# A change to a kernel

A Trainium2 kernel in raw Bass. Each change is traced through the code before it is run; then its result is given, and at the end why.

## The inputs

From the reference program:

~~~python
D_MODEL = 1024
BATCH = 1
SEQ = 512
DEPTH = 2
CHUNK = 64
N_A_LAYERS = DEPTH // 2
N_B_LAYERS = DEPTH - N_A_LAYERS
MLA_HEADS = 8
Q_LORA = 384
KV_LORA = 256
NOPE_DIM = 128
ROPE_DIM = 64
V_DIM = 128
ROPE_THETA = 10000.0
Q_BLOCK = 128
B_HEADS = 16
B_HEAD_DIM = 64
LEFT_CHUNKS = 8
BAND = (LEFT_CHUNKS + 1) * CHUNK
MAX_REL = 256
REL_TABLE = MAX_REL + CHUNK
D_FF = -(-8 * D_MODEL // (3 * 256)) * 256
EPS = 1e-6
DEPTH_2 = 1
N_HEADS = 8
HEAD_DIM = 64
N_KV_GROUPS = 2
HEADS_PER_GROUP = N_HEADS // N_KV_GROUPS
ATTN_WIDTH = N_HEADS * HEAD_DIM
KV_WIDTH = N_KV_GROUPS * HEAD_DIM
CMP_BLOCK = 32
CMP_STRIDE = 16
CMP_HIDDEN = 128
SEL_BLOCK = 64
SEL_TOP = 16
WINDOW = 512
Q_CHUNK = 64
FORCE_BONUS = 1.0e4
NEG_INF = -1.0e30
CONV_CH = 512
CONV_WIDTH = 31
FFN_DIM = 2816
FFN_CONV_WIDTH = 3
NORM_EPS = 1e-6
IN_SIZES = (ATTN_WIDTH, KV_WIDTH, KV_WIDTH, KV_WIDTH, KV_WIDTH, KV_WIDTH, KV_WIDTH,
            3 * N_HEADS, 2 * CONV_CH, 2 * D_MODEL)
N_IN = sum(IN_SIZES)
def setup_inputs(seed=0):
    out = dict(first_inputs(seed))
    for name, value in second_inputs(seed + 1).items():
        if name != "x":
            out[name + "_2"] = value
    return out
def setup_inputs(seed=0):
    import zlib
    import numpy as np
    out = dict(_drawn_inputs(seed))
    spreads = {}
    factors = {'norm1_g_2': 4.783,
     'cmp_pe_k_2': 8.0,
     'cmp_pe_v_2': 7.585,
     'cmp_k_w1_2': 5.377,
     'cmp_k_w2_2': 5.47,
     'conv_dw_b_2': 8.0,
     'conv_ln_g_2': 5.845,
     'conv_ln_b_2': 22.098,
     'norm2_g_2': 2.827,
     'ffn_dw_b_2': 7.447}
    for name, (base, spread) in spreads.items():
        noise = np.random.default_rng([zlib.crc32(name.encode()), seed]).standard_normal(out[name].shape)
        drawn = base * np.exp(spread * noise) if base else spread * noise
        out[name] = __import__('jax').numpy.asarray(drawn.astype(out[name].dtype))
    for name, factor in factors.items():
        out[name] = (out[name] * factor).astype(out[name].dtype)
    return out
~~~

## The kernel

This version passes the check below. Parts that the changes do not touch are left out, as marked.

~~~python
import numpy as np
import concourse.bass as bass
from concourse import mybir
from concourse.alu_op_type import AluOpType as ALU
F32 = mybir.dt.float32
F32R = mybir.dt.float32r
I32 = mybir.dt.int32
ACT = mybir.ActivationFunctionType
AX = mybir.AxisListType
P = 128
T = 512
D = 1024
KD = D // P
# ... lines 14 to 16 left out
HEADS_A, NOPE, ROPE = 8, 128, 64
PAIRS_B = 8
PAIRS_C = 4
QT = T // P
# ... lines 21 to 31 left out
    at = 0
# ... lines 33 to 111 left out
    at, where = 0, {}
# ... lines 113 to 127 left out
        at, n = CONST_AT[name]
# ... lines 129 to 147 left out
class Signal:
    def __init__(self, nc, name, unit=1):
        self.sem, self.unit, self.value, self.after, self.known = nc.alloc_semaphore(name), unit, 0, {}, False
    def done(self, *keys):
        self.value += self.unit
        for key in keys:
            self.after[key] = self.value
        return self.sem, self.unit
    def at(self, key):
        return self.sem, self.after[key] if self.known else 1
# ... lines 158 to 160 left out
    def wait_ge(self, sem, value):
        return self
    def then_inc(self, sem, value):
        return self
# ... lines 165 to 168 left out
def build(nc, x_in, pos_in, stream, gains_in, consts_in, rel_in, w1_in, out):
    n_units = weight_units(None)[0]
    KB = 1024
# ... lines 172 to 174 left out
    HH, HL = X + 16 * KB, X + 32 * KB
    WR = X + 48 * KB
    Y = WR + 24 * KB
    R = Y + 16 * KB
    C = R + 88 * KB
    x = sb("x", [P, KD, T], X)
    hh = sb("hh", [P, KD, T], HH, F32R)
    hl = sb("hl", [P, KD, T], HL, F32R)
# ... lines 183 to 205 left out
    h2h = sb("h2h", [P, KD, T], R2, F32R)
    h2l = sb("h2l", [P, KD, T], R2 + 16 * KB, F32R)
    R3 = R2 + 32 * KB
    qB = [sb(f"qB{b}", [P, T], R3 + 2 * KB * b) for b in range(2)]
    kB = [sb(f"kB{b}", [P, T], R3 + 4 * KB + 2 * KB * b) for b in range(2)]
    vB = [sb(f"vB{b}", [P, QT, P], R3 + 8 * KB + 2 * KB * b) for b in range(2)]
    probsB = [sb(f"probsB{j}", [P, 1280], R3 + 12 * KB + 5 * KB * j) for j in range(2)]
    PTB = [sb(f"PTB{h}", [P, 1280], Y + 5 * KB * h) for h in range(2)]
    vtmpB = sb("vtmpB", [P, T], Y + 10 * KB)
# ... lines 215 to 227 left out
    tmp = [sb(f"tmp{j}", [P, T], C + 2 * KB * j) for j in range(8)]
    rs = [sb(f"rs{j}", [P, T], C + 16 * KB + 2 * KB * ((j + 2) % 3)) for j in range(3)]
# ... lines 230 to 246 left out
    bank = [nc.alloc_psum_tensor(f"bank{j}", [P, T], F32) for j in range(8)]
# ... lines 248 to 252 left out
    ident, ones = cc("ident"), cc("ones")
# ... lines 254 to 263 left out
    proj, summed = Signal(nc, "projected"), Signal(nc, "summed")
    scored, turned, mixed = Signal(nc, "scored"), Signal(nc, "transposed"), Signal(nc, "mixed")
    high, squared, expd = Signal(nc, "high_part"), Signal(nc, "squared"), Signal(nc, "exponent")
    spread, made = Signal(nc, "transposed_copied"), Signal(nc, "function_applied")
    evicted, low, stats = Signal(nc, "evicted"), Signal(nc, "low_part"), Signal(nc, "statistic")
    first_low = Signal(nc, "first_weight_low")
    normed, joined, formed = Signal(nc, "normalised"), Signal(nc, "joined"), Signal(nc, "vector_formed")
    every = raw_in + x_got + bias_got + w1_got + [
        gains_got, consts_got, later_gains_got, later_consts_got, first_low, pos_got, mask_got, rel_got, rel_put, bias_put, out_put, w_hi, w_lo, proj, summed, scored,
        turned, mixed, high, squared, expd, spread, made, evicted, low, stats, normed, joined, formed]
# ... lines 274 to 283 stand in the diff
            slot.append(slot[last_in[j]] if j in last_in else
                        (sb(f"own_hi{u}", [P, 1024], at, F32R), sb(f"own_lo{u}", [P, 1024], at + 4 * KB, F32R)))
        else:
            j = min((0, 1), key=lambda i: last_in.get(i, -1))
            slot.append((whi[j], wlo[j]))
        before.append(last_in.get(j))
# ... lines 290 to 296 stand in the diff
                e.wait_ge(*proj.at(("qB", PAIRS_B - 1)))
            elif i == 5:
                e.wait_ge(*high.at(("A", NA - 1, 1)))
# ... lines 300 to 310 left out
    def round_unit(e):
        u = turn["act"]
        turn["act"] += 1
        if u >= n_units:
            return
        e.wait_ge(*raw_in[u % 2].at(u))
        if before[u] is not None:
            e.wait_ge(*proj.at(("unit", before[u])))
        own_slot_free(e, u)
        e.activation(slot[u][0][:, :], raw[u % 2][:, :], ACT.Copy).then_inc(*w_hi.done(u))
# ... lines 321 to 329 left out
    def next_unit(e):
        u = turn["pe"]
        turn["pe"] += 1
        low_done(e, u)
        return u
# ... lines 335 to 339 left out
    def project(e, bk, hb, lb, key, ks=KD, between={}):
        u = next_unit(e)
        for k in range(ks):
            if k in between:
                between[k]()
            mm = product(e, u, k, bank[bk][:, :], hb[:, k, :], lb[:, k, :], k == 0, k == ks - 1)
        mm.then_inc(*proj.done(key, ("unit", u)))
# ... lines 347 to 395 left out
    def pe_transposes(e, n, tiles, pb, banks=(5, 6)):
        for t in tiles:
            b = turn_bank("turn_pe", banks)
            e.wait_ge(*normed.at((n, t)))
            if ("copied", b) in turn:
                e.wait_ge(*spread.at(turn["copied", b]))
            for k in range(t + 1):
                mm = e.transpose(bank[b][:, k * P:(k + 1) * P], pb[:, PO[t] + k * P:PO[t] + (k + 1) * P], ident)
            mm.then_inc(*turned.done((n, t)))
            turn["copied", b] = (n, t)
    def act_spread(e, n, tiles, banks=(5, 6)):
        for t in tiles:
            b = turn_bank("turn_act", banks)
            e.wait_ge(*turned.at((n, t)))
            e.activation(PT[:, 0:t + 1, t * P:(t + 1) * P], bank[b][:, 0:W(t)].rearrange("p (k c) -> p k c", c=P),
                         ACT.Copy).then_inc(*spread.done((n, t)))
    def pe_times_v(e, n, vf, r0, r1, first=True, last=True):
        e.wait_ge(*spread.at((n, ORDER[-1])))
# ... lines 414 to 417 left out
    def pe_token_major(e, n, src, banks=(5, 6)):
        b = turn_bank("turn_pe", banks)
        e.wait_ge(*evicted.at(n))
        if ("copied", b) in turn:
            e.wait_ge(*spread.at(turn["copied", b]))
        for t in range(QT):
            mm = e.transpose(bank[b][:, t * P:(t + 1) * P], src[:, t * P:(t + 1) * P], ident)
        mm.then_inc(*turned.done(n))
        turn["copied", b] = n
    def act_token_major(e, n, dst, banks=(5, 6)):
        b = turn_bank("turn_act", banks)
        e.wait_ge(*turned.at(n))
        e.activation(dst[:, :, :], bank[b][:, :].rearrange("p (k c) -> p k c", c=P), ACT.Copy).then_inc(*spread.done(n))
    def dve_scale(e, bk, r, dst, key):
        e.tensor_tensor(dst, bank[bk][:, :], r[:, :], ALU.mult).then_inc(*evicted.done(key))
    def act_square(e, dst, src, key):
        e.activation(dst[:, :], src, ACT.Square).then_inc(*squared.done(key))
    def pe_sum(e, bk, src, first, last, key):
        e.matmul(bank[bk][:, :], ones, src, start=first, stop=last).then_inc(*summed.done(key))
# ... lines 437 to 445 left out
    def dve_low(e, lo, src, gain, hi, key):
        e.wait_ge(*high.at(key))
        e.scalar_tensor_tensor(lo, src, gain, hi.bitcast(F32), ALU.mult, ALU.subtract).then_inc(*low.done(key))
# ... lines 449 to 455 left out
    def dve_table(e, n):
# ... lines 457 to 464 left out
        elif n in (2, 9):
            op = e.tensor_scalar(kk_[:, :], ang[:, :], float(1.0 / TWO_PI), 0.0 if n == 2 else 0.25, ALU.mult, ALU.add)
        elif n in (3, 10):
            op = e.tensor_scalar(kk_[:, :], kk_[:, :], MAGIC, None, ALU.add)
        elif n in (4, 11):
            op = e.tensor_scalar(kk_[:, :], kk_[:, :], -MAGIC, None, ALU.add)
        elif n in (5, 12):
            op = e.scalar_tensor_tensor(r[:, :], kk_[:, :], -c1, ang[:, :], ALU.mult, ALU.add)
        elif n in (6, 13):
            op = e.scalar_tensor_tensor(r[:, :], kk_[:, :], -c2, r[:, :], ALU.mult, ALU.add)
        elif n in (7, 14):
            op = e.scalar_tensor_tensor(r[:, :], kk_[:, :], -c3, r[:, :], ALU.mult, ALU.add)
        elif n == 8:
            op = e.tensor_scalar(r[:, :], r[:, :], PI32, -PI32, ALU.min, ALU.max)
        elif n == 15:
            e.tensor_scalar(r[:, :], r[:, :], float(np.pi / 2), None, ALU.add).then_inc(*formed.done("quarter"))
            e.wait_ge(*formed.at("quarter"))
            op = e.tensor_scalar(r[:, :], r[:, :], PI32, -PI32, ALU.min, ALU.max)
        op.then_inc(*formed.done(("table", n)))
    LAT = {0: "q", 1: "q", 2: "q", 3: "kv", 4: "kv"}
# ... lines 485 to 490 stand in the diff
    def latents_pe(e):
        e.wait_ge(*formed.at("warm"))
        for _ in range(16):
            e.matmul(bank[4][:, 0:P], tmp[3][:, 0:P], tmp[3][:, 0:P], start=True, stop=True)
        u = next_unit(e)
        for k in range(KD + 1):
            if k < KD:
                e.wait_ge(*high.at(("pre0", k)))
                e.matmul(bank[5][:, :], slot[u][0][:, k * P:(k + 1) * P], hh[:, k, :], start=k == 0, stop=False)
                e.matmul(bank[5][:, :], slot[u][1][:, k * P:(k + 1) * P], hh[:, k, :], start=False, stop=False)
            if k:
                e.wait_ge(*low.at(("pre0", k - 1)))
                mm = e.matmul(bank[5][:, :], slot[u][0][:, (k - 1) * P:k * P], hl[:, k - 1, :], start=False, stop=k == KD)
        mm.then_inc(*proj.done("kr", ("unit", u)))
# ... lines 505 to 511 stand in the diff
            6: lambda: spread_tokens_pe(e, 0, "q", 36)})
    def latent_root_act(e, name):
        if name == "x":
# ... lines 515 to 520 left out
    def latent_inverse_act(e, name):
        e.wait_ge(*summed.at((name, "inverse")))
        e.activation(rs[("x", "q", "kv").index(name)][:, :], bank[R_BANK[name]][:, :], ACT.Copy).then_inc(*made.done((name, "inv")))
    def latent_act(e, m):
        g = gg("gq", m) if m < 3 else gg("gkv", m - 3)
        e.wait_ge(*proj.at(("a", m)))
        e.activation(cqh[:, m, :], bank[m][:, :], ACT.Copy, scale=g).then_inc(*high.done(("a", m)))
# ... lines 528 to 530 left out
    def latents_act(e):
# ... lines 532 to 534 left out
        round_unit(e)
        e.wait_ge(*gains_got.at(0))
        e.wait_ge(*consts_got.at(0))
        for k in range(KD):
            if k == 4:
                round_unit(e)
            if k in X_PIECES:
                e.wait_ge(*x_got[X_PIECES.index(k)].at(0))
            e.activation(hh[:, k, :], x[:, k, :], ACT.Copy, scale=gg("pre0", k)).then_inc(*high.done(("pre0", k)))
# ... lines 544 to 550 stand in the diff
        e.activation(sinT[:, :], rr[:, :], ACT.Sin).then_inc(*made.done("sin"))
        round_unit(e)
        latent_act(e, 1)
        e.wait_ge(*formed.at(("table", 15)))
        e.activation(cosT[:, :], rr_cos[:, :], ACT.Sin).then_inc(*made.done("cos"))
        latent_root_act(e, "x")
        round_unit(e)
# ... lines 558 to 561 left out
        round_unit(e)
# ... lines 563 to 567 left out
    def latent_low_dve(e, m):
        e.wait_ge(*squared.at(("a", m)))
        e.scalar_tensor_tensor(cql[:, m, :], bank[m][:, :], gg("gq", m) if m < 3 else gg("gkv", m - 3),
                               cqh[:, m, :].bitcast(F32), ALU.mult, ALU.subtract).then_inc(*low.done(("a", m)))
# ... lines 572 to 586 left out
    def latents_dve(e):
# ... lines 588 to 590 left out
        e.wait_ge(*consts_got.at(0))
        for k in range(KD):
            if k == 4:
                first_low_dve(e, 1)
# ... lines 595 to 601 stand in the diff
        latent_low_dve(e, 0)
        for n in tables:
            dve_table(e, n)
        latent_low_dve(e, 1)
# ... lines 606 to 618 left out
        dve_scale(e, 5, rs[0], tmp[6][:, :], "kr")
# ... lines 620 to 629 left out
    NA = HEADS_A // 2
    def rope_act(e, key, src):
        for a in range(4):
            b = a ^ 1
            e.activation(swapA[32 * a:32 * a + 32, :], src[32 * b:32 * b + 32, :], ACT.Copy).then_inc(*made.done((key, "swap", a)))
    def rope_dve(e, key, src, dst, between=None):
# ... lines 636 to 644 left out
    def mla_output_pe(e, u, at, p, which, i):
        name, c0, n, j = UNIT_A[which][i]
        if name == "q1" and p:
            e.wait_ge(*stats.at(((("A", p - 1), 1), "min", 1)))
        if (name, p) == ("q0", 0):
            e.wait_ge(*evicted.at("kr"))
            e.wait_ge(*low.at(("a", 2)))
        if (name, p) == ("k0", 0):
            e.wait_ge(*low.at(("a", 4)))
        if BEFORE_A[name] in ("v0", "v1"):
            if p:
                e.wait_ge(*spread.at((BEFORE_A[name], p - 1)))
# ... lines 657 to 660 left out
        mm.then_inc(*(proj.done((name, p), ("unit", u)) if i == len(UNIT_A[which]) - 1 else proj.done((name, p))))
# ... lines 662 to 668 left out
    def mla_values_pe(e, p, i):
# ... lines 670 to 673 left out
        mm.then_inc(*turned.done((f"v{i}", p)))
    def mla_values_act(e, p):
        if p >= 2:
            e.wait_ge(*mixed.at(("A", p - 2, 1)))
        for i in range(2):
            e.wait_ge(*turned.at((f"v{i}", p)))
            e.activation(vA[p % 2][i][:, :, :], bank[6 - i][:, :].rearrange("p (k c) -> p k c", c=P), ACT.Copy)\
                .then_inc(*spread.done((f"v{i}", p)))
# ... lines 682 to 687 left out
    def mla_evict_dve(e, p, name):
        e.wait_ge(*proj.at((name, p)))
        if name == "q0" and p >= 2:
            e.wait_ge(*scored.at((("A", p - 2), 1, 3)))
        if name in ("v0", "v1") and p:
            e.wait_ge(*turned.at((name, p - 1)))
# ... lines 694 to 697 left out
    def mla_scores_pe(e, p):
        b = p % 2
        e.wait_ge(*formed.at(("rope", p)))
        for part, rotary in enumerate((((0, 0), (1, 0), (0, 2), (1, 2)), ((0, 1), (1, 1), (0, 3), (1, 3)))):
            opened = set()
            if part:
                e.wait_ge(*spread.at(("v0", p)))
            if part and p:
                e.wait_ge(*low.at(("A", p - 1, 1)))
# ... lines 707 to 712 left out
            for h, t in sorted(rotary, key=lambda ht: (ht[1] == 3, ht)):
                bk, c = SPOT_A[h, t]
                e.matmul(bank[bk][:, c:c + W(t)], qn[b][h][:, t * P:(t + 1) * P], kn[b][h][:, 0:W(t)],
                         start=False, stop=True, skip_group_check=True).then_inc(*scored.done((("A", p), h, t)))
    def mla_mins_dve(e, p):
        if p:
            e.wait_ge(*turned.at((("A", p - 1), 1, 2)))
# ... lines 720 to 722 left out
        for h, t in ((0, 0), (0, 2), (1, 0), (1, 2), (0, 1), (1, 1), (0, 3), (1, 3)):
            bk, c = SPOT_A[h, t]
            st, pb = 16 * h, probsA[h]
            e.wait_ge(*scored.at((("A", p), h, t if t else 2)))
            e.tensor_tensor_reduce(out=pb[:, PO[t]:PO[t] + W(t)], in0=bank[bk][:, c:c + W(t)], in1=maskA[:, T - W(t):T],
                                   scale=-SCALE_A, scalar=HUGE, op0=ALU.add, op1=ALU.min,
                                   accum_out=stat[:, st + t:st + t + 1]).then_inc(*stats.done(((("A", p), h), "min", t)))
    def mla_exp_act(e, p):
        for h in range(2):
            if p:
                e.wait_ge(*stats.at(((("A", p - 1), h), "inv")))
        for h, t in ((0, 0), (0, 2), (1, 0), (1, 2), (0, 1), (1, 1), (0, 3), (1, 3)):
            st, r = 16 * h, probsA[h][:, PO[t]:PO[t] + W(t)]
            e.wait_ge(*stats.at(((("A", p), h), "min", t)))
            e.activation(r, r, ACT.Exp, scale=-1.0, bias=stat[:, st + t:st + t + 1],
                         accum_out=stat[:, st + 4 + t:st + 5 + t]).then_inc(*expd.done(((("A", p), h), t)))
    def mla_transposes_pe(e, p, h):
        if h == 0:
            e.wait_ge(*stats.at(((("A", p), 1), "min", 3)))
        for i, parts in enumerate(TURNED):
            if (h, i) == (1, 2):
                e.wait_ge(*spread.at((("A", p), 0, 2)))
            for k, c in parts:
                bk = (2 * h, 2 * h + 1, 4)[i]
                for t in range(k, QT):
                    e.wait_ge(*normed.at(((("A", p), h), t)))
                    mm = e.transpose(bank[bk][:, c + (t - k) * P:c + (t - k + 1) * P],
                                     probsA[h][:, PO[t] + k * P:PO[t] + (k + 1) * P], ident)
            mm.then_inc(*turned.done((("A", p), h, i)))
    def mla_spread_act(e, p, h):
        for i, (at, w) in enumerate(((0, 512), (512, 512), (1024, 256))):
            e.wait_ge(*turned.at((("A", p), h, i)))
            e.activation(PTB[h][:, at:at + w], bank[(2 * h, 2 * h + 1, 4)[i]][:, 0:w], ACT.Copy)\
                .then_inc(*spread.done((("A", p), h, i)))
    MIXED_IN = (7, 1)
    def mla_times_v_pe(e, p, h):
        e.wait_ge(*spread.at((("A", p), h, 2)))
        if p == 0:
            e.wait_ge(*spread.at(("v1", 0)))
        for k in range(QT):
            mm = e.matmul(bank[MIXED_IN[h]][:, k * P:T], vA[p % 2][h][:, k, :], PTB[h][:, PT_AT[k]:PT_AT[k] + T - k * P],
                          start=k == 0, stop=k == QT - 1)
        mm.then_inc(*mixed.done(("A", p, h)))
    def mla_out_act(e, p, h):
        e.wait_ge(*mixed.at(("A", p, h)))
        e.activation(oh[:, 2 * p + h, :], bank[MIXED_IN[h]][:, :], ACT.Copy).then_inc(*high.done(("A", p, h)))
    def mla_out_dve(e, p, h):
        e.wait_ge(*high.at(("A", p, h)))
        e.tensor_tensor(ol[:, 2 * p + h, :], bank[MIXED_IN[h]][:, :], oh[:, 2 * p + h, :].bitcast(F32), ALU.subtract)\
            .then_inc(*low.done(("A", p, h)))
    def mla_pe(e):
# ... lines 774 to 777 left out
        u, at = mla_unit_pe(e, 1, 0, (0,))
        spread_tokens_pe(e, 1, "kv", 40)
# ... lines 780 to 783 left out
        for p in range(NA):
            more = p + 1 < NA
            mla_scores_pe(e, p)
            if more:
                mla_unit_pe(e, 0, p + 1)
                mla_unit_pe(e, 1, p + 1)
# ... lines 790 to 795 stand in the diff
                u, at = mla_unit_pe(e, 2, p + 1, (0,))
            mla_transposes_pe(e, p, 1)
            if more:
                mla_unit_pe(e, 2, p + 1, (1, 2), u, at)
# ... lines 800 to 811 stand in the diff
        latent_act(e, 4)
        latent_root_act(e, "kv")
        round_unit(e)
# ... lines 815 to 817 left out
        round_unit(e)
        e.wait_ge(*later_gains_got.at(0))
        round_unit(e)
        mla_values_act(e, 0)
        e.wait_ge(*rel_put.at(0))
        shifted = bass.AP(tensor=rel_dram.tensor, offset=P - 1, ap=[[640, 16], [-1, P], [1, T]])
# ... lines 824 to 831 stand in the diff
            mla_spread_act(e, p, 0)
            if more:
                mla_rope_act(e, p + 1)
                round_unit(e)
            mla_spread_act(e, p, 1)
# ... lines 837 to 845 stand in the diff
        latent_low_dve(e, 4)
        latent_square_dve(e, 4)
        latent_mean_dve(e, "kv", KVL)
# ... lines 849 to 857 left out
        mla_evict_dve(e, 0, "v1")
        for p in range(NA):
            more = p + 1 < NA
            mla_mins_dve(e, p)
            if more:
                mla_evict_dve(e, p + 1, "q0")
            dve_normalise(e, (("A", p), 0), probsA[0], 0)
            if more:
# ... lines 866 to 876 left out
    def out_blocks_pe(e, u, m, ks):
        for k in ks:
            mm = product(e, u, k, bank[OUT_BANK[m]][:, :], oh[:, k, :], ol[:, k, :], k == 0, k == KD - 1)
        return mm
# ... lines 881 to 888 left out
    def spread_tokens_pe(e, bk, key, col):
        e.wait_ge(*stats.at((key, "tokens")))
        for t in range(QT):
            mm = e.matmul(bank[bk][:, t * P:(t + 1) * P], stat[:, col + t:col + t + 1].to_broadcast([P, P]), ident,
                          start=True, stop=True)
        mm.then_inc(*summed.done((key, "inverse")))
    def add_square(e, key, m, through):
        e.wait_ge(*squared.at((key, m)))
        if m > 1:
            e.wait_ge(*formed.at((key, "sq", m - 1)))
        e.tensor_tensor(tmp[7][:, :], tmp[7][:, :], through[m % len(through)][:, :], ALU.add).then_inc(*formed.done((key, "sq", m)))
    def square_tile(e, key, m, src, through):
        if m > len(through):
            e.wait_ge(*formed.at((key, "sq", m - len(through))))
        act_square(e, through[m % len(through)] if m else tmp[7], src, (key, m))
    def token_root_pe(e, key, spare, sums):
# ... lines 905 to 910 left out
        spread_tokens_pe(e, 7, key, 12)
# ... lines 912 to 915 left out
        e.wait_ge(*summed.at((key, "tokens")))
        e.activation(stat[:, 12:16], bank[sums][:, 0:QT], ACT.Sqrt, scale=1.0 / D, bias=cc("eps"))\
            .then_inc(*made.done((key, "root")))
# ... lines 919 to 932 stand in the diff
            out_blocks_pe(e, u, m, range(KD)).then_inc(*proj.done((key, m), ("unit", u)))
# ... lines 934 to 940 stand in the diff
            square_tile(e, key, m, y[:, m, :], bank[2:4])
            if m == KD - 3:
                root_table_act(e, key)
        e.wait_ge(*proj.at((key, KD - 1)))
        act_square(e, tmp[0], bank[(KD - 1) % 2][:, :], (key, KD - 1))
        round_unit(e)
        token_root_act(e, key, 7)
    def out_dve(e, key):
        for m in range(KD):
            if m == KD - 1:
                add_square(e, key, m - 1, bank[2:4])
            e.wait_ge(*(squared.at((key, m)) if m == KD - 1 else proj.at((key, m))))
            e.tensor_copy(y[:, m, :], bank[OUT_BANK[m]][:, :]).then_inc(*evicted.done((key, m)))
            if 2 <= m < KD - 1:
                add_square(e, key, m - 1, bank[2:4])
        token_root_dve(e, key)
    def join_pe(e, key, outs):
        us = [next_unit(e) for _ in outs]
        def of_high(k, i):
            bk, out_key, second = outs[i]
            wh, wl = (w[:, k * P:(k + 1) * P] for w in slot[us[i]])
# ... lines 962 to 965 left out
        def of_low(k, i):
            bk, out_key, second = outs[i]
            e.wait_ge(*low.at((key, "second", k) if second else (key, k)))
            mm = e.matmul(bank[bk][:, :], slot[us[i]][0][:, k * P:(k + 1) * P], (h2l if second else hl)[:, k, :],
                          start=False, stop=k == KD - 1)
            if k == KD - 1:
                mm.then_inc(*proj.done(out_key, ("unit", us[i])))
# ... lines 973 to 984 left out
    def project_and_root_pe(e, bk, hb, lb, out_key, key):
# ... lines 986 to 990 left out
        mm.then_inc(*proj.done(out_key, ("unit", u)))
    def join_act(e, key, gain, through, second=None, both=True):
        for k in range(KD):
            e.wait_ge(*joined.at((key, k)))
            e.activation(hh[:, k, :], x[:, k, :], ACT.Copy, scale=gg(gain, k)).then_inc(*high.done((key, k)))
            square_tile(e, key, k, x[:, k, :], through)
            if second:
                e.activation(h2h[:, k, :], x[:, k, :], ACT.Copy, scale=gg(second, k)).then_inc(*high.done((key, "second", k)))
        join_root_act(e, key, both)
    def join_root_act(e, key, both=True):
# ... lines 1001 to 1005 left out
        e.activation(rs[0][:, :], bank[6][:, :], ACT.Copy).then_inc(*made.done((key, "inv")))
# ... lines 1007 to 1014 left out
    def join_dve(e, key, before, post, gain, through, second=None):
# ... lines 1016 to 1032 left out
    def ffn_pe(e, key, conv):
# ... lines 1034 to 1046 left out
        for half in range(2):
            for kk in range(KF // 2):
                u = next_unit(e)
                if (half, kk) == (0, 0):
                    e.wait_ge(*low.at((key, KF - 2)))
                if (half, kk) == (0, KF // 2 - 1):
                    e.wait_ge(*low.at((key, KF - 1)))
                end = kk == KF // 2 - 1
                for r, m in ([(r, m) for m in range(4) for r in range(2)] if end
# ... lines 1056 to 1060 left out
                    if end and r == 1:
                        mm.then_inc(*(proj.done((key, "down", 4 * half + m), ("unit", u)) if m == 3
# ... lines 1063 to 1106 left out
    def ffn_dve(e, key, conv):
        for j in range(KF):
            b0 = 2 - 2 * (j % 2)
            for r, part in enumerate(("gate", "up")):
                e.wait_ge(*proj.at((key, part, j)))
                if j and not conv:
                    e.wait_ge(*(low.at((key, j - 1)) if r else formed.at((key, "product", j - 1))))
# ... lines 1114 to 1134 left out
            e.tensor_tensor(fl[:, j, :], u[:, :], fh[:, j, :].bitcast(F32), ALU.subtract).then_inc(*low.done((key, j)))
# ... lines 1136 to 1170 left out
    def pair_transposes_pe(e, n, probs, banks=TURNED_IN):
        for t in ORDER:
            e.wait_ge(*stats.at(((n, 1), "min", t)))
        for h in range(2):
            for i, parts in enumerate(TURNED):
                for k, c in parts:
                    bk = banks[h][i]
                    for t in range(k, QT):
                        e.wait_ge(*normed.at(((n, h), t)))
                        mm = e.transpose(bank[bk][:, c + (t - k) * P:c + (t - k + 1) * P],
                                         probs[h][:, PO[t] + k * P:PO[t] + (k + 1) * P], ident)
                mm.then_inc(*turned.done((n, h, i)))
    def pair_spread_act(e, n, PTs, banks=TURNED_IN):
        for h in range(2):
            for i, (at, w) in enumerate(((0, 512), (512, 512), (1024, 256))):
                e.wait_ge(*turned.at((n, h, i)))
                e.activation(PTs[h][:, at:at + w], bank[banks[h][i]][:, 0:w], ACT.Copy).then_inc(*spread.done((n, h, i)))
    def pair_times_v_pe(e, n, vf, PTs, banks=TURNED_IN, first=True, last=True):
        for k, i in ((0, 0), (1, 1), (3, 1), (2, 2)):
            e.wait_ge(*spread.at((n, 1, max(i, banks[1].index(7)) if 7 in banks[1] else i)))
            for h in range(2):
                mm = e.matmul(bank[7][64 * h:64 * h + 64, k * P:T], vf(k, h), PTs[h][:, PT_AT[k]:PT_AT[k] + T - k * P],
                              start=first and k == 0, stop=last and i == 2, skip_group_check=True)
        mm.then_inc(*mixed.done(n))
    SCALE_B = 64.0 ** -0.5
    def load_bias(e, p, h):
        if p:
            e.wait_ge(*stats.at(((("B", p - 1), h), "min", 3)))
# ... lines 1199 to 1212 stand in the diff
        e.tensor_scalar(corner, corner, 0.0, MASKED, ALU.mult, ALU.add).then_inc(*formed.done(("B", p, h, "mask")))
        e.wait_ge(*formed.at(("B", p, h, "mask")))
        if p:
            e.wait_ge(*turned.at((("B", p - 1), h, 2)))
        pair_mins_dve(e, ("B", p), h, probsB[h], biasB[h], SCALE_B)
    def b_first_pe(e):
        join_pe(e, "j1", ((3, ("vB", 0), False), (0, ("kB", 0), False), (1, ("qB", 0), True), (5, ("vB", 1), False)))
        project_and_root_pe(e, 7, hh, hl, ("kB", 1), "j1")
    def b_first_act(e):
# ... lines 1222 to 1228 stand in the diff
        dve_scale(e, 0, rs[0], kB[0][:, :], ("kB", 0))
# ... lines 1230 to 1264 stand in the diff
            more = p + 1 < PAIRS_B
            for h in range(2):
                if p:
                    e.wait_ge(*stats.at((((("B", p - 1), h)), "inv")))
                act_exp(e, (("B", p), h), probsB[h], 16 * h)
# ... lines 1270 to 1276 stand in the diff
            pair_spread_act(e, ("B", p), PTB)
            if more:
                round_unit(e)
                if p:
                    round_unit(e)
    def b_dve(e):
        b_first_dve(e)
        for p in range(PAIRS_B):
# ... lines 1285 to 1303 stand in the diff
            e.tensor_tensor(ol[:, p, :], bank[7][:, :], oh[:, p, :].bitcast(F32), ALU.subtract).then_inc(*low.done(("B", p)))
    def c_first_pe(e):
        join_pe(e, "j3", ((5, "g", False), (0, ("za", 0), False), (1, ("zg", 0), False), (2, ("gate", 0), False)))
        for c in range(4):
            if c:
                e.wait_ge(*evicted.at(("za", c - 1)))
                project(e, 0, hh, hl, ("za", c))
                e.wait_ge(*evicted.at(("zg", c - 1)))
                project(e, 1, hh, hl, ("zg", c))
            for j in range(3):
# ... lines 1314 to 1317 left out
                if (c, j) == (0, 1):
                    project_and_root_pe(e, 2 + j % 2, hh, hl, ("gate", 3 * c + j), "j3")
                else:
                    project(e, 2 + j % 2, hh, hl, ("gate", 3 * c + j))
# ... lines 1322 to 1324 left out
        mm.then_inc(*turned.done("g"))
# ... lines 1326 to 1354 left out
    def c_values_pe(e, br, bk):
        for t in range(QT):
            mm = e.transpose(bank[bk][:, t * P:(t + 1) * P], tmp[6][:, t * P:(t + 1) * P], ident)
        mm.then_inc(*turned.done(("vC", br)))
    def c_values_act(e, br, bk):
        e.wait_ge(*turned.at(("vC", br)))
        e.activation(vC[br][:, :, :], bank[bk][:, :].rearrange("p (k c) -> p k c", c=P), ACT.Copy).then_inc(*spread.done(("vC", br)))
# ... lines 1362 to 1380 left out
    def c_first_act(e):
        join_act(e, "j3", "norm1", bank[3:5])
        e.wait_ge(*proj.at(("unit", FIRST["C"] + 1)))
# ... lines 1384 to 1395 left out
        e.wait_ge(*turned.at("g"))
        e.activation(gtok[:, :, :], bank[5][:, :].rearrange("p (k c) -> p k c", c=P)[:, :, 0:24], ACT.Sigmoid)\
            .then_inc(*made.done("gtok"))
        for s in range(2):
# ... lines 1400 to 1403 left out
            for g in range(2):
                r = slice(64 * g, 64 * g + 64)
                e.activation(kp[s][0:64, g, :], tmp[5 + s][r, :], ACT.Copy).then_inc(*made.done(("kp", s, 2 * g)))
                e.activation(kp[s][64:128, g, 0:T - 1], tmp[5 + s][r, 1:T], ACT.Copy).then_inc(*made.done(("kp", s, 2 * g + 1)))
# ... lines 1408 to 1420 left out
        for c in range(4):
            tb = 2 + c % 2
            e.wait_ge(*formed.at(("unit", c)))
# ... lines 1424 to 1501 left out
            e.tensor_tensor(zc[:, c, :], zc[:, c, :], rs[2][:, :], ALU.mult).then_inc(*formed.done(("unit", c)))
# ... lines 1503 to 1658 left out
    def c_dve(e):
        c_first_dve(e)
        c_bias_dve(e, 0)
        for i in range(NC_):
            p, br = i // 2, i % 2
            for h in range(2):
                if br == 0:
                    e.wait_ge(*formed.at(("biasC", p, h)))
                if i:
                    e.wait_ge(*turned.at((("C", i - 1), h, 2)))
# ... lines 1669 to 1684 left out
    def c_out_dve(e, p):
        e.wait_ge(*mixed.at(("C", 2 * p + 1)))
        e.tensor_scalar(oh[:, p, :], bank[7][:, :], 1.0, None, ALU.mult).then_inc(*formed.done(("C", p, "high")))
        e.wait_ge(*formed.at(("C", p, "high")))
        e.tensor_tensor(ol[:, p, :], bank[7][:, :], oh[:, p, :].bitcast(F32), ALU.subtract).then_inc(*low.done(("C", p)))
# ... lines 1690 to 1697 left out
    def attn_branch_pe(e, m, u):
        for k in range(4):
            mm = product(e, u, k, bank[2 * (m % 2)][:, :], oh[:, k, :], ol[:, k, :], k == 0, k == 3)
        mm.then_inc(*proj.done(("attn_br", m), ("unit", u)))
    def merge_pe(e):
        us = [next_unit(e), next_unit(e)]
        for m in range(2):
            conv_branch_pe(e, m, us[m])
        e.wait_ge(*low.at(("C", 3)))
# ... lines 1707 to 1712 left out
        for m in range(KD):
# ... lines 1714 to 1718 left out
            for k in range(KD):
                if m == 0:
                    e.wait_ge(*low.at(("merge", k)))
                mm = product(e, u, k, bank[m % 2][:, :], mh[:, k, :], ml[:, k, :], k == 0, k == KD - 1)
            mm.then_inc(*proj.done(("x", m), ("unit", u)))
        u = next_unit(e)
        for k in range(KD):
            e.wait_ge(*low.at(("x2", k)))
            mm = product(e, u, k, bank[2][:, :], hh[:, k, :], hl[:, k, :], k == 0, k == KD - 1)
        mm.then_inc(*proj.done(("F2", "gate", 0), ("unit", u)))
# ... lines 1729 to 1731 left out
    def merge_act(e):
        for m in range(KD):
            round_unit(e)
            e.wait_ge(*formed.at(("merge", m)))
            e.activation(mh[:, m, :], tmp[2 + m % 2][:, :], ACT.Copy).then_inc(*high.done(("merge", m)))
        root_table_act(e, "x2")
        for m in range(KD):
            round_unit(e)
            e.wait_ge(*joined.at(("x2", m)))
            e.activation(hh[:, m, :], x[:, m, :], ACT.Copy, scale=gg("norm2", m)).then_inc(*high.done(("x2", m)))
            square_tile(e, "x2", m, x[:, m, :], bank[4:6])
        join_root_act(e, "x2", False)
    def merge_dve(e):
        for m in range(KD):
# ... lines 1746 to 1754 left out
            e.tensor_tensor(ml[:, m, :], tmp[ta][:, :], mh[:, m, :].bitcast(F32), ALU.subtract).then_inc(*low.done(("merge", m)))
# ... lines 1756 to 1774 left out
    def sync_program(e):
        x_v = x_in.rearrange("(k p) t -> p k t", p=P)
        e.dma_start(raw[0][:, :], stream[0, :, :]).then_inc(*raw_in[0].done(0))
        for i, k in enumerate(X_PIECES):
            if i == 3:
                e.dma_start(raw[1][:, :], stream[1, :, :]).then_inc(*raw_in[1].done(1))
            last = (X_PIECES + (KD,))[i + 1]
            e.dma_start(x[:, k:last, :], x_v[:, k:last, :]).then_inc(*x_got[i].done(0))
        load_units(e)
    def gpsimd_program(e):
        low_units(e)
# ... lines 1786 to 1797 stand in the diff
        c_pe(e)
        merge_pe(e)
        ffn_pe(e, "F2", True)
    def scalar_program(e):
        latents_act(e)
        mla_act(e)
        out_act(e, "oA")
        join_act(e, "j0", "fpre0", bank[4:6])
        ffn_act(e, "F0", False)
        b_act(e)
        out_act(e, "oB")
        join_act(e, "j2", "fpre1", bank[4:6])
        ffn_act(e, "F1", False)
# ... lines 1811 to 1830 left out
        turn.update(pe=0, act=0, turn_pe=0, turn_act=0)
# ... lines 1832 to 1897 left out
~~~

## The check

Each version is built for the chip and then run in the instruction-level simulator with its race detector on. The run must end, and the outputs must be finite and agree with the reference within bounds. A version can fail by a data race, a semaphore race, a deadlock, NaN or inf, wrong values, a read of memory that it has not written, or a refusal by the build. The simulator fills memory that was never written with NaN and refuses most reads of bytes that still belong to an earlier tile.

## Change 1, to the kernel above

~~~diff
--- before.py
+++ after.py
@@ -274,10 +274,10 @@
     X_PIECES = (0, 1, 2, 4, 6)
     turn = {}
     FIRST = {"F0": 26, "B": 92, "F1": 124, "C": 190}
-    OWN_AT = {"F0": (72, 80, 64), "B": (0, 8, 16), "F1": (48, 56, 36), "C": (0, 8, 16)}
+    OWN_AT = {"F0": (72, 80, 64), "B": (0, 8, 16), "F1": (48, 56, 36, 40), "C": (0, 8, 16)}
     slot, before, last_in = [], [], {}
     for u in range(n_units):
-        own = [(n, i) for n in FIRST for i, d in enumerate(((-4, 0), (-3, 1), (3,))) if u - FIRST[n] in d]
+        own = [(n, i) for n in FIRST for i, d in zip(range(len(OWN_AT[n])), ((-4, 0), (-3, 1), (3,), (-6,))) if u - FIRST[n] in d]
         if own:
             j = own[0]
             at = R + KB * OWN_AT[j[0]][j[1]]
@@ -290,7 +290,7 @@
         last_in[j] = u
     def own_slot_free(e, u):
         for n, b in FIRST.items():
-            i = {-4: 1, -3: 3, 3: 5}.get(u - b)
+            i = {-4: 1, -3: 3, 3: 5, -6: 7 if n == "F1" else None}.get(u - b)
             if i is not None and n in ("B", "C"):
                 e.wait_ge(*proj.at(("unit", b - 11 + i)))
             elif i is not None and n == "F1":
@@ -485,6 +485,7 @@
     R_AT = {"x": 48, "q": 36, "kv": 40}
     R_BANK = {"x": 4, "q": 0, "kv": 1}
     SQ_INTO = {0: tmp[1], 1: bank[6], 2: bank[7], 3: tmp[2], 4: bank[7]}
+    X_THROUGH = (bank[6], bank[7], bank[3], bank[4])
     def latent_sums_pe(e, name, key, src):
         e.wait_ge(*formed.at(key))
         token_sums_pe(e, R_BANK[name], src, True, True).then_inc(*summed.done((name, "tokens")))
@@ -505,7 +506,7 @@
         project(e, 0, hh, hl, ("a", 0))
         project(e, 1, hh, hl, ("a", 1))
         project(e, 2, hh, hl, ("a", 2), between={2: lambda: latent_sums_pe(e, "x", ("x", "sq", KD - 1), tmp[7])})
-        project(e, 3, hh, hl, ("a", 3), between={2: lambda: spread_tokens_pe(e, 4, "x", 48)})
+        project(e, 3, hh, hl, ("a", 3), between={6: lambda: spread_tokens_pe(e, 4, "x", 48)})
         e.wait_ge(*made.at(("x", "inv")))
         project(e, 4, hh, hl, ("a", 4), between={
             1: lambda: latent_sums_pe(e, "q", ("lat", "sq", 2), tmp[1]),
@@ -544,7 +545,7 @@
         for k in range(KD):
             if k == 2:
                 round_unit(e)
-            square_tile(e, "x", k, x[:, k, :], bank[6:8])
+            square_tile(e, "x", k, x[:, k, :], X_THROUGH)
         round_unit(e)
         latent_act(e, 0)
         e.wait_ge(*formed.at(("table", 8)))
@@ -595,7 +596,7 @@
             dve_low(e, hl[:, k, :], x[:, k, :], gg("pre0", k), hh[:, k, :], ("pre0", k))
         tables = iter(range(16))
         for k in range(1, KD):
-            add_square(e, "x", k, bank[6:8])
+            add_square(e, "x", k, X_THROUGH)
             dve_table(e, next(tables))
             if k > 2:
                 dve_table(e, next(tables))
@@ -790,6 +791,7 @@
             else:
                 u = next_unit(e)
                 e.wait_ge(*low.at(("A", p - 1, 1)))
+                e.wait_ge(*spread.at(("v1", p)))
                 out_blocks_pe(e, u, 0, (0, 1, 2))
             mla_transposes_pe(e, p, 0)
             if more:
@@ -800,12 +802,12 @@
             else:
                 out_blocks_pe(e, u, 0, (3, 4))
             mla_times_v_pe(e, p, 0)
+            if not more:
+                out_blocks_pe(e, u, 0, (5,))
+            mla_times_v_pe(e, p, 1)
             if more:
                 mla_values_pe(e, p + 1, 0)
                 mla_values_pe(e, p + 1, 1)
-            else:
-                out_blocks_pe(e, u, 0, (5,))
-            mla_times_v_pe(e, p, 1)
         return u
     def mla_act(e):
         round_unit(e)
@@ -824,8 +826,6 @@
         e.dma_start(bias_dram, shifted).then_inc(*bias_put.done(0))
         for p in range(NA):
             more = p + 1 < NA
-            if p:
-                mla_out_act(e, p - 1, 1)
             mla_exp_act(e, p)
             if more:
                 round_unit(e)
@@ -837,9 +837,9 @@
             if more:
                 round_unit(e)
             mla_out_act(e, p, 0)
+            mla_out_act(e, p, 1)
             if more:
                 mla_values_act(e, p + 1)
-        mla_out_act(e, NA - 1, 1)
     def mla_dve(e):
         e.wait_ge(*made.at(("q", "inv")))
         mla_evict_dve(e, 0, "q0")
@@ -919,14 +919,14 @@
     def token_root_dve(e, key):
         e.wait_ge(*made.at((key, "root")))
         e.reciprocal(stat[:, 12:16], stat[:, 12:16]).then_inc(*stats.done((key, "tokens")))
-    def out_pe(e, key, u, done):
-        last = ("A", NA - 1, 1) if key == "oA" else ("B", PAIRS_B - 1)
-        us = (u, next_unit(e))
-        out_blocks_pe(e, us[1], 1, (0, 1, 2))
-        e.wait_ge(*low.at(last))
-        for i, k in enumerate((done, 3)):
-            out_blocks_pe(e, us[i], i, range(k, KD)).then_inc(*proj.done((key, i), ("unit", us[i])))
-        for m in range(2, KD):
+    def out_pe(e, key, begun, ahead):
+        n = len(begun)
+        u = next_unit(e)
+        out_blocks_pe(e, u, n, range(ahead))
+        e.wait_ge(*low.at(("A", NA - 1, 1) if key == "oA" else ("B", PAIRS_B - 1)))
+        for m, (um, done) in enumerate(begun + [(u, ahead)]):
+            out_blocks_pe(e, um, m, range(done, KD)).then_inc(*proj.done((key, m), ("unit", um)))
+        for m in range(n + 1, KD):
             u = next_unit(e)
             if m >= 4:
                 e.wait_ge(*evicted.at((key, m - 2)))
@@ -934,7 +934,8 @@
         token_root_pe(e, key, 6, 7)
     def out_act(e, key):
         for m in range(KD - 1):
-            round_unit(e)
+            if m or key == "oA":
+                round_unit(e)
             if m in (1, 2, 3):
                 round_unit(e)
             e.wait_ge(*evicted.at((key, m)))
@@ -1199,14 +1200,17 @@
         elif h == 0:
             e.wait_ge(*bias_put.at(0))
         e.dma_start(biasB[h][:, :], bias_dram[2 * p + h, :, :]).then_inc(*bias_got[h].done(p))
+    VALUES_IN = (7, 6) + (5,) * (PAIRS_B - 2)
+    def values_of(p):
+        return tmp[7] if p == 1 else vtmpB
     def b_values_pe(e, p):
-        e.wait_ge(*evicted.at(("vB", p) if p else ("kB", 1)))
+        e.wait_ge(*evicted.at(("vB", p)))
         for t in range(QT):
-            mm = e.transpose(bank[5 if p else 7][:, t * P:(t + 1) * P], vtmpB[:, t * P:(t + 1) * P], ident)
+            mm = e.transpose(bank[VALUES_IN[p]][:, t * P:(t + 1) * P], values_of(p)[:, t * P:(t + 1) * P], ident)
         mm.then_inc(*turned.done(("vB", p)))
     def b_values_act(e, p):
         e.wait_ge(*turned.at(("vB", p)))
-        e.activation(vB[p % 2][:, :, :], bank[5 if p else 7][:, :].rearrange("p (k c) -> p k c", c=P), ACT.Copy).then_inc(*spread.done(("vB", p)))
+        e.activation(vB[p % 2][:, :, :], bank[VALUES_IN[p]][:, :].rearrange("p (k c) -> p k c", c=P), ACT.Copy).then_inc(*spread.done(("vB", p)))
     def b_mins_dve(e, p, h):
         e.wait_ge(*bias_got[h].at(p))
         corner = biasB[h][0:CHUNK, T - CHUNK:T]
@@ -1222,7 +1226,6 @@
         join_act(e, "j1", "kvsrc", (bank[2], bank[4]), "pre1", False)
         load_bias(e, 0, 0)
         load_bias(e, 0, 1)
-        b_values_act(e, 0)
     def b_first_dve(e):
         join_dve(e, "j1", ("F0", "down"), "fpost0", "kvsrc", (bank[2], bank[4]), "pre1")
         dve_scale(e, 1, rs[0], qB[0][:, :], ("qB", 0))
@@ -1230,35 +1233,47 @@
         dve_scale(e, 3, rs[0], vtmpB[:, :], ("vB", 0))
         e.wait_ge(*proj.at(("kB", 1)))
         dve_scale(e, 7, rs[0], kB[1][:, :], ("kB", 1))
+        dve_scale(e, 5, rs[0], values_of(1)[:, :], ("vB", 1))
     def b_pe(e):
         b_first_pe(e)
         for p in range(PAIRS_B):
             more = p + 1 < PAIRS_B
-            e.wait_ge(*evicted.at(("qB", p) if p else ("vB", 0)))
+            e.wait_ge(*evicted.at(("qB", p) if p else ("kB", 0)))
             pair_scores_pe(e, ("B", p), qB[p % 2], kB[p % 2])
-            if more:
-                if p == 0:
-                    b_values_pe(e, 0)
-                else:
-                    project(e, 5, hh, hl, ("vB", p + 1))
-                if p:
-                    e.wait_ge(*stats.at(((("B", p), 1), "min", 1)))
-                    project(e, 6, hh, hl, ("kB", p + 1))
+            if p == 0:
+                e.wait_ge(*evicted.at(("vB", 1)))
+                project(e, 5, h2h, h2l, ("qB", 1))
+                b_values_pe(e, 0)
+                e.wait_ge(*stats.at(((("B", 0), 1), "min", 1)))
+                b_values_pe(e, 1)
+                e.wait_ge(*spread.at(("vB", 0)))
+            elif more:
+                e.wait_ge(*evicted.at(("vB", p + 1)))
+                project(e, 5, hh, hl, ("kB", p + 1))
+                e.wait_ge(*stats.at(((("B", p), 1), "min", 1)))
+                project(e, 6, h2h, h2l, ("qB", p + 1))
+                e.wait_ge(*evicted.at(("kB", p + 1)))
                 b_values_pe(e, p + 1)
             else:
-                u = next_unit(e)
                 e.wait_ge(*low.at(("B", p - 1)))
-                out_blocks_pe(e, u, 0, range(6))
+                out_blocks_pe(e, u, 0, (5, 6))
+                e.wait_ge(*stats.at(((("B", p), 1), "min", 1)))
+                u1 = next_unit(e)
+                out_blocks_pe(e, u1, 1, range(4))
             if p:
                 e.wait_ge(*low.at(("B", p - 1)))
             pair_transposes_pe(e, ("B", p), probsB)
             if more:
-                e.wait_ge(*spread.at(("vB", p + 1)))
-                project(e, 5, h2h, h2l, ("qB", p + 1))
+                e.wait_ge(*(spread.at(("vB", p + 1)) if p else evicted.at(("qB", 1))))
+            if p + 2 < PAIRS_B:
+                project(e, 5, hh, hl, ("vB", p + 2))
+            elif more:
+                u = next_unit(e)
+                out_blocks_pe(e, u, 0, range(5))
             else:
-                out_blocks_pe(e, u, 0, (6,))
+                out_blocks_pe(e, u1, 1, (4, 5, 6))
             pair_times_v_pe(e, ("B", p), lambda k, h: vB[p % 2][:, k, 64 * h:64 * h + 64], PTB)
-        return u
+        return u, u1
     def b_act(e):
         b_first_act(e)
         for p in range(PAIRS_B):
@@ -1270,7 +1285,10 @@
             if more:
                 load_bias(e, p + 1, 0)
                 load_bias(e, p + 1, 1)
-                round_unit(e)
+            round_unit(e)
+            if p == 0:
+                b_values_act(e, 0)
+            if more:
                 b_values_act(e, p + 1)
             if p:
                 e.wait_ge(*mixed.at(("B", p - 1)))
@@ -1285,19 +1303,18 @@
             more, nb = p + 1 < PAIRS_B, (p + 1) % 2
             b_mins_dve(e, p, 0)
             b_mins_dve(e, p, 1)
-            if more:
-                e.wait_ge(*proj.at(("vB", p + 1)))
-                if p == 0:
-                    e.wait_ge(*turned.at(("vB", 0)))
-                dve_scale(e, 5, rs[0], vtmpB[:, :], ("vB", p + 1))
+            if p and more:
+                e.wait_ge(*proj.at(("kB", p + 1)))
+                dve_scale(e, 5, rs[0], kB[nb][:, :], ("kB", p + 1))
             dve_normalise(e, (("B", p), 0), probsB[0], 0)
             dve_normalise(e, (("B", p), 1), probsB[1], 16)
             if more:
-                if p:
-                    e.wait_ge(*proj.at(("kB", p + 1)))
-                    dve_scale(e, 6, rs[0], kB[nb][:, :], ("kB", p + 1))
                 e.wait_ge(*proj.at(("qB", p + 1)))
-                dve_scale(e, 5, rs[0], qB[nb][:, :], ("qB", p + 1))
+                dve_scale(e, 6 if p else 5, rs[0], qB[nb][:, :], ("qB", p + 1))
+            if p + 2 < PAIRS_B:
+                e.wait_ge(*proj.at(("vB", p + 2)))
+                e.wait_ge(*turned.at(("vB", p + 1 if p else 0)))
+                dve_scale(e, 5, rs[0], vtmpB[:, :], ("vB", p + 2))
             e.wait_ge(*mixed.at(("B", p)))
             e.tensor_scalar(oh[:, p, :], bank[7][:, :], 1.0, None, ALU.mult).then_inc(*formed.done(("B", p, "high")))
             e.wait_ge(*formed.at(("B", p, "high")))
@@ -1786,12 +1803,12 @@
     def tensor_program(e):
         latents_pe(e)
         u = mla_pe(e)
-        out_pe(e, "oA", u, 6)
+        out_pe(e, "oA", [(u, 6)], 3)
         join_pe(e, "j0", ((2, ("F0", "gate", 0), False), (3, ("F0", "up", 0), False), (0, ("F0", "gate", 1), False),
                           (1, ("F0", "up", 1), False)))
         ffn_pe(e, "F0", False)
-        u = b_pe(e)
-        out_pe(e, "oB", u, 7)
+        u, u1 = b_pe(e)
+        out_pe(e, "oB", [(u, 7), (u1, 7)], 3)
         join_pe(e, "j2", ((2, ("F1", "gate", 0), False), (3, ("F1", "up", 0), False), (0, ("F1", "gate", 1), False),
                           (1, ("F1", "up", 1), False)))
         ffn_pe(e, "F1", False)
~~~

### Trace

1. The hunks, in order.
 - OWN_AT["F1"] gains offset 40 for unit 118 (F1 = 124, minus 6). own_slot_free gets a case for it.
 - X squares rotate through banks 6, 7, 3, 4 instead of 6, 7. The spread of the "x" inverse moves from k = 2 to k = 6 of a3.
 - MLA: a new wait on spread ("v1", p); both mla_times_v_pe now precede mla_values_pe; mla_out_act(p, 1) moves into its own trip.
 - out_pe takes a list of begun blocks. out_act skips its first round_unit for "oB".
 - B: values use banks 7, 6, 5, with tmp[7] as the source for p = 1. kB now goes through bank 5 and qB through bank 6; vB is projected one trip further ahead. The first scores wait on ("kB", 0). ACT gains a round in the last trip.

2. X squares. With four targets: m=1 bank 7, m=2 bank 3, m=3 bank 4, m=4 bank 6, m=5 bank 7 behind sq 1, m=6 bank 3 behind sq 2, m=7 bank 4 behind sq 3. add_square uses the same tuple. Bank 4 also takes 16 warm matmuls. Does ACT at m=3 follow them? The round_unit at k == 2 is unit 2, with before[2] = 0, so it waits on proj ("unit", 0), which comes after the warm matmuls on TensorE. The Trainium skill's tensor engine page says matmuls complete in program order. Ordered.

3. Bank 3 is projected into by a3, and bank 4 by the token sums. Both stand behind latent_sums_pe in a2, which waits on formed ("x", "sq", 7), the last DVE read of the squares. Latent squares reuse banks 6 and 7 after ACT's wait on table 8. That table is issued in trip k=6, after sq 4 and sq 5 were read. Moving the spread to k=6 leaves it before the wait on made ("x", "inv"). No cycle.

4. Own slots. Each takes 8 KB: F1 has 48-56, 56-64, 36-44 and now 40-48. The last two overlap at 40-44: the high part of unit 118 and the low part of unit 127. Their keys differ, so before[127] does not name 118. The regular slots run 116, 117, 119, 122, 123, so before[123] = 119. ACT waits on proj of unit 119 before it reaches unit 127, and unit 118 precedes 119 on TensorE. The low part of 127 depends on its high part. Ordered, although only transitively.

5. For unit 118 the free wait is proj ("qB", 7). Offset 40-48 lies where the existing F1 slots already rely on that wait. The full base layout is left out, but R3 + 22 KB must fit in 88 KB, so R2 is near R + 32 KB and this is h2h/h2l space, last read by qB7.

6. MLA. After spread(p, 1), ACT drains bank 7 and then bank 1. TensorE issues both times_v before the values, and each waits only on spreads issued earlier. values_act(p+1) waits on mixed (p-1, 1), which is older. At p=3 out block 0 starts behind spread ("v1", 3), done in ACT trip 2. No cycle appears. DVE's out_dve placement is partly left out, but its wait on high is now met earlier.

7. B units. The join takes 92-95 and kB1 takes 96. p=0 takes 97 (qB1) and 98 (vB2); p=1 takes 99 kB2, 100 qB2, 101 vB3; p=6 takes 114 kB7, 115 qB7, 116 out 0; p=7 takes 117; out_pe takes 118 to 123. The old order vB, kB, qB gave the same stream.

8. Does ACT round unit 118 before it blocks on evicted ("oB", 0)? TensorE needs 118 before it finishes blocks 0 and 1. The printed MLA rounds give 0-19 before out_act, the two units 18 and 19. The same out_act for oB then puts 116 and 117 in place, so the round added at p=7 is 118. In a ring slot it would wait on 116, which is unfinished; the new own slot removes that wait. Afterwards 119 waits 116, 122 waits 117, 123 waits 119, 124 waits 120: all reachable with evicted (m-2). The count rests partly on rounds left out.

9. B, p=0. DVE evicts qB0, kB0, vB0, kB1, vB1. TensorE waits on vB1 before qB1 in bank 5, which also covers kB1 in bank 7 and vB0 for the transposes. Values 1 enter bank 6 behind min 1. The wait after the transposes is evicted ("qB", 1), not spread ("vB", 1). Do scores 1 reuse bank 6 too early? pair_times_v_pe waits on spreads that ACT issues after b_values_act(1). Closed.

10. B, p=1 and the middle trips. Bank 5 passes kB, values, vB(p+2), each behind evicted or spread. Bank 6 holds qB until evicted ("qB", p+1) before the next scores. vtmpB is rewritten behind turned ("vB", p+1), or vB0 at p=0. tmp[7] is consumed at turned ("vB", 1), long before oB squares. kB[nb] was last read by scores p-1.

11. Last trips. At p=6 block 0 takes k 0-4 in bank 5 after spread vB7, with low (B, 5) already awaited. At p=7 it takes 5, 6 after low (B, 6). Block 1 takes 0-3 after min 1, then 4-6. Both finish with k=7. Each k occurs once.

12. First scores. The wait was evicted ("vB", 0) and is now ("kB", 0), while DVE may still read bank 3 for vB0. If pair_scores_pe writes bank 3 with no wait of its own, that is a race. Its body and bank table are left out, so this stays open; printed lines show only that it uses bank 6 and not 5.

13. Weighing. Every printed order closes. The riskiest new access is unit 118's slot over 127's, closed by `e.wait_ge(*proj.at(("unit", before[u])))` at unit 123. The unseen score banks against bank 3 are the main remaining risk and would give a data race. The forecast is a pass, with that reserve.

Verdict before the run: it passes the check (chance of passing: 64 in 100).

### Result

The version failed with a data race.

~~~text
PsumBankConflict: PSUM bank conflict (core 0): PE WRITE(bank3) and the earlier DVE READ(bank3) both use PSUM bank 3, partitions 0-31, and nothing orders them: the earlier instruction is DVE instruction #425 and engine PE is only synchronized with DVE instructions through #424.
Prior Instruction I-14645 : DVE TensorTensor out=[dt.float32@vtmpB_100_set:[[512, 128], [1, 512]]] in=[dt.float32@bank3_set:[[512, 128], [1, 512]], dt.float32@rs0_132_set:[[512, 128], [1, 512]]] op=AluOpType.mult  update:S[evicted]++1
Current Instruction I-4447 :  PE Matmult out=[dt.float32@bank3_set:[[512, 128], [1, 512]]] in=[dt.float32@kB0_92_set+32768:[[512, 64], [1, 512]], dt.float32@qB0_90_set+33152:[[512, 64], [1, 128]]] start_tensor_calc=True stop_tensor_calc=True tile_size=(64, 128) tile_position=(64, 0)  update:S[scored]++1
~~~

## Trying a fix

Step 12 of the trace found this: DVE #425 reads bank 3 into vtmpB for ("vB", 0), while PE's ("kB", 0) wait covers only #424 before the score matmul writes bank 3. The first scores must wait on ("vB", 0), the later eviction.

~~~diff
--- before.py
+++ after.py
@@ -1239,5 +1239,5 @@
         for p in range(PAIRS_B):
             more = p + 1 < PAIRS_B
-            e.wait_ge(*evicted.at(("qB", p) if p else ("kB", 0)))
+            e.wait_ge(*evicted.at(("qB", p) if p else ("vB", 0)))
             pair_scores_pe(e, ("B", p), qB[p % 2], kB[p % 2])
             if p == 0:
~~~

DVE evicts qB0, kB0 and vB0 in that order, so the wait on ("vB", 0) covers banks 1, 0 and 3, as before the change. DVE reaches it without any score, so no cycle arises. Banks 7 and 5 are guarded by ("vB", 1). The remaining risk is later in B or in oB: unit 118's slot, the left-out OUT_BANK and a possible overlap of tmp[7]. The printed orders close, so a pass is likely. Chance of passing: 83 in 100.

The patched version passed the check.

The run confirms that waiting for `("vB", 0)` closes the reported race and that no later fault shows in the check; the patched version was not run on a chip. The patch cures the fault. It takes back one line of the change and gives up the overlap of vB0's scaling with the first scores. The other hunks passed only together, so none is proven alone. The printed code shows no second place to mend.

## Why change 1 failed

The deciding rule is in the Trainium skill's PSUM page: two engines that use one bank and quadrant must be ordered. A counting wait orders only the increments up to its value, so on the in-order signal `evicted` a wait for an earlier key leaves out the next read. Before the change the first scores waited one increment later, and that covered the read of bank 3. TensorE's own queue order could not help, because it orders nothing about DVE's read.

On a chip, overlap raises `PSUM_COLLISION` and corrupts reads, and a score matmul landing before the read replaces vB0. Whether the timing meets it is not run.

The trace in hindsight. Step 12 found the exact place and the right failure, then left it open, and step 13 forecast a pass. The claim in step 13 that every printed order closes passed over this pair, which no printed line orders.

Printed facts pointed further. One head's scores take 128 + 256 + 384 + 512 = 1280 columns, so a pair whose scores are all held at once needs at least five banks; the body that would show this is left out. Bank 5 receives a projection straight after the scores with no wait on `stats`, and bank 7 still holds kB1 or mixed values, which leaves 0 to 4 and 6. Five of those six are needed, so bank 3 was very probable.

The removed wait said the same. The scores do not read `vtmpB`, and the old `b_values_pe(e, 0)` waited on the later `("kB", 1)`, so what the wait for `("vB", 0)` added over one for `("kB", 0)` before the scores served only bank 3.

Step 9 listed the DVE order and the wait on `("vB", 1)` without setting the scores ahead of it. Step 11 puts block 0 "in bank 5", but the printed code names only `OUT_BANK[m]`, whose values are not shown.

To carry over. When a change swaps a wait for an earlier key of the same counting signal, list what the skipped increments protected, including PSUM banks still being read, and count the banks that the next writer must use.
